# A change to a kernel

A Trainium2 kernel in Tile. Each change is traced through the code before it is run; then its result is given, and at the end why.

## The inputs

From the reference program:

~~~python
D_MODEL = 1024
BATCH = 1
SEQ = 512
DEPTH = 1
GRID_W = 64
N_HEADS = 16
HEAD_DIM = D_MODEL // N_HEADS
ATTN_WIDTH = N_HEADS * HEAD_DIM
WIN_ROWS = 8
WIN_COLS = 16
Q_COLS = 16
K_COLS = 32
N_CBLK = GRID_W // Q_COLS
LRU_WIDTH = D_MODEL
LRU_BLOCKS = 16
LRU_BLOCK = LRU_WIDTH // LRU_BLOCKS
LRU_C = 8.0
CONV_W = 4
CONV_LEFT = 2
D_FF = 2816
FFN_RES = 0.5
EPS = 1e-6
IN_WIDTH = 2 * LRU_WIDTH + 3 * ATTN_WIDTH + 2 * D_MODEL
kernel_name = 'hybrid_rglru_natten_macaron_block'
_drawn_inputs = setup_inputs
def setup_inputs(seed: int = 0) -> dict:
    key = jax.random.key(seed)
    ks = jax.random.split(key, 20)
    f32 = jnp.float32
    nrm = lambda k, shape, s: jax.random.normal(k, shape, f32) * s
    u = jax.random.uniform(ks[10], (DEPTH, 2, LRU_WIDTH), f32, minval=0.9, maxval=0.999)
    sg = u ** (1.0 / LRU_C)
    lru_lambda = jnp.log(sg) - jnp.log1p(-sg)
    return {
        'x': jax.random.normal(ks[0], (BATCH, SEQ, D_MODEL), f32),
        'norm_ffn1': 1.0 + nrm(ks[1], (DEPTH, D_MODEL), 0.02),
        'w_ffn1_gu': nrm(ks[2], (DEPTH, D_MODEL, 2 * D_FF), D_MODEL ** -0.5),
        'w_ffn1_down': nrm(ks[3], (DEPTH, D_FF, D_MODEL), D_FF ** -0.5),
        'norm_mix': 1.0 + nrm(ks[4], (DEPTH, D_MODEL), 0.02),
        'w_in': nrm(ks[5], (DEPTH, D_MODEL, IN_WIDTH), D_MODEL ** -0.5),
        'conv_w': nrm(ks[6], (DEPTH, CONV_W, LRU_WIDTH), CONV_W ** -0.5),
        'conv_b': nrm(ks[7], (DEPTH, LRU_WIDTH), 0.01),
        'lru_w_gates': nrm(ks[8], (DEPTH, 2, 2, LRU_BLOCKS, LRU_BLOCK, LRU_BLOCK), LRU_BLOCK ** -0.5),
        'lru_b_gates': nrm(ks[9], (DEPTH, 2, 2, LRU_WIDTH), 0.1),
        'lru_lambda': lru_lambda,
        'q_norm': 1.0 + nrm(ks[11], (DEPTH, HEAD_DIM), 0.02),
        'k_norm': 1.0 + nrm(ks[12], (DEPTH, HEAD_DIM), 0.02),
        'rel_pos_bias': nrm(ks[13], (DEPTH, N_HEADS, 2 * WIN_ROWS - 1, 2 * WIN_COLS - 1), 0.1),
        'w_out': nrm(ks[14], (DEPTH, D_MODEL, D_MODEL), D_MODEL ** -0.5),
        'norm_ffn2': 1.0 + nrm(ks[15], (DEPTH, D_MODEL), 0.02),
        'w_ffn2_gu': nrm(ks[16], (DEPTH, D_MODEL, 2 * D_FF), D_MODEL ** -0.5),
        'w_ffn2_down': nrm(ks[17], (DEPTH, D_FF, D_MODEL), D_FF ** -0.5),
    }
def setup_inputs(seed=0):
    import zlib
    import numpy as np
    out = dict(_drawn_inputs(seed))
    spreads = {}
    factors = {'norm_ffn1': 5.866,
     'norm_mix': 6.441,
     'lru_b_gates': 4.611,
     'q_norm': 8.0,
     'k_norm': 8.0,
     'rel_pos_bias': 26.106,
     'norm_ffn2': 24.843,
     'conv_b': 5.657}
    for name, (base, spread) in spreads.items():
        noise = np.random.default_rng([zlib.crc32(name.encode()), seed]).standard_normal(out[name].shape)
        drawn = base * np.exp(spread * noise) if base else spread * noise
        out[name] = __import__('jax').numpy.asarray(drawn.astype(out[name].dtype))
    for name, factor in factors.items():
        out[name] = (out[name] * factor).astype(out[name].dtype)
    return out
~~~

## The kernel

This version passes the check below. Parts that the changes do not touch are left out, as marked.

~~~python
from contextlib import ExitStack, nullcontext
import numpy as np
import concourse.bass as bass
import concourse.tile as tile
from concourse import mybir
from concourse._compat import with_exitstack
from concourse.masks import make_identity
F32 = mybir.dt.float32
F32R = mybir.dt.float32r
AF = mybir.ActivationFunctionType
ALU = mybir.AluOpType
PSUM = bass.MemoryType.PSUM
AX = mybir.AxisListType
P = 128
T = 512
D = 1024
KT = D // P
DFF = 2816
FT = DFF // P
NH = 16
HD = 64
EPS = 1e-6
ROWS, GW = 8, 64
NCB, QC = 4, 16
KSTART = [0, 8, 24, 40]
BIAS = [slice(0, 192), slice(192, 448), slice(192, 448), slice(448, 640)]
EDGE = {0: (((0, 1), (1, 0)), 2), 3: (((2, 1), (1, 2)), 0)}
G = 8 * ROWS
SSTART = {0: 0, 3: 32}
CONV_W = 4
C_G1, C_GM, C_G2 = 0, 8, 16
C_CW, C_CB = 24, 56
C_BG = 64
C_LAM = 96
C_QN, C_KN = 112, 113
NSMALL = 114
LEAD_W = {0: 1, 1: 1, 2: 2, 4: 4}
NLEAD = 6
NPLAIN = 4, 0
DTAIL = 3
EHALF = 5
AHEAD = 4
NWARM = 8
GB_BATCH = (range(0, 4), range(4, 6), range(6, 7), range(7, 8))
ATT_LAG = 4, 2
LRU_PLAN = [
    ("root", range(4), range(39, 47)),
    ("scan", range(4), (42, 43, 44, 46, 47, 48, 49, 50)),
    ("cut", range(8), (0, 3, 8, 13, 18, 23, 41, 45)),
    ("fetch", range(8), (0, 4, 9, 14, 19, 24, 44, 48)),
    ("gates", range(8), (2, 7, 12, 17, 22, 27, 47, 51)),
    ("decay", range(4), range(29, 37)),
    ("use", range(6), (12, 13, 17, 18, 22, 23, 27, 28, 32, 33, 37, 38)),
    ("decay", range(4, 6), range(52, 56)),
    ("root", range(4, 6), (56, 56, 57, 57)),
    ("scan", range(4, 6), range(58, 62)),
    ("use", range(6, 8), (58, 59, 62, 63)),
    ("decay", range(6, 8), (60, 61, 64, 65)),
    ("root", range(6, 8), (66, 66, 67, 67)),
    ("scan", range(6, 8), range(68, 72)),
]
RATE = {
    "xr": {"att": 0.0, "lru": 2.75},
    "t0": {"att": 0.0, "lru": 3.25},
    "t1": {"att": 0.75, "tail": 0.75, "lru": 2},
    "g": {"att": 0.7, "tail": 0.7, "lru": 1.5, "v": 0.5, "prep": 0.25},
}
@with_exitstack
def block_kernel(ctx: ExitStack, tc, a, out):
    nc = tc.nc
    const = ctx.enter_context(tc.tile_pool(name="const", bufs=1))
    wpool = ctx.enter_context(tc.tile_pool(name="wpool", bufs=3))
    xpool = ctx.enter_context(tc.tile_pool(name="xpool", bufs=1))
    big = ctx.enter_context(tc.tile_pool(name="big", bufs=1))
    tiny = ctx.enter_context(tc.tile_pool(name="tiny", bufs=2))
    acc = ctx.enter_context(tc.tile_pool(name="acc", bufs=4, space=PSUM))
    aux = ctx.enter_context(tc.tile_pool(name="aux", bufs=4, space=PSUM))
    dram = ctx.enter_context(tc.tile_pool(name="dram", bufs=1, space=bass.MemoryType.DRAM))
    uid = [0]
    mark = {}
    def nm(s):
        uid[0] += 1
        return f"{s}_{uid[0]}"
    NBIG = 43
    def big_t(dt=F32, shape=(P, T), n="b"):
        return big.tile(list(shape), dt, tag="big", bufs=NBIG, name=nm(n))
    def pair_t():
        return big.tile([P, 2, T], F32, tag="pair", bufs=4, name=nm("pair"))
    def acc_t():
        return acc.tile([P, T], F32, tag="acc", name=nm("acc"))
    def aux_t():
        return aux.tile([P, T], F32, tag="aux", name=nm("aux"))
    small = const.tile([P, NSMALL], F32, name="small")
    nc.scalar.dma_start(small, a["small"])
    xd = dram.tile([KT, P, T], F32, name="xd")
    vd = [dram.tile([ROWS, GW, T], F32, name=nm("vd")) for _ in range(2)]
    xres = [None] * KT
    ident = const.tile([P, P], F32, name="ident")
    make_identity(nc, ident)
    ones = const.tile([P, P], F32, name="ones")
    nc.vector.memset(ones, 1.0)
    for _ in range(NWARM):
        nc.tensor.matmul(aux_t()[:, :P], ones, ones, start=True, stop=True)
    warm = const.tile([P, 1], F32, name="warm")
    nc.scalar.activation(warm, ones[:, 0:1], AF.Sqrt)
    def split(raw, H, L, act=True):
        if act:
            nc.scalar.activation(H, raw, AF.Copy)
        else:
            nc.vector.tensor_copy(H, raw)
        return nc.vector.tensor_tensor(L, raw, H.bitcast(F32), ALU.subtract)
    nld = [0]
    def raw_t():
        return wpool.tile([P, 1024], F32, tag="wraw", bufs=3, name=nm("wraw"))
    def hl_t():
        return (wpool.tile([P, 1024], F32R, tag="wh", bufs=4, name=nm("wh")),
                wpool.tile([P, 1024], F32R, tag="wl", bufs=4, name=nm("wl")))
    def load_w(src, n, act=True):
        raw = raw_t()
        H, L = hl_t()
        s = slice(0, n)
        ld = nc.sync.dma_start(raw[:, s], src[:, s])
        if nld[0] < 8:
            tc.keep_in_program_order(ld)
        nld[0] += 1
        with tc.high_priority():
            split(raw[:, s], H[:, s], L[:, s], act)
        return H, L
    def mm3(ps, wh, wl, xh, xl, first, last, skip=False):
        nc.tensor.matmul(ps, wh, xh, start=first, stop=False, skip_group_check=skip)
        nc.tensor.matmul(ps, wh, xl, start=False, stop=False, skip_group_check=skip)
        mark["mm"] = nc.tensor.matmul(ps, wl, xh, start=False, stop=last, skip_group_check=skip)
    def feat_chunk(src, nk, xh, xl, ps, k0, ktot, act=True, mid=None):
        H, L = load_w(src, nk * P, act)
        for k in range(nk):
            s = slice(k * P, (k + 1) * P)
            kk = k0 + k
            mm3(ps, H[:, s], L[:, s], xh[kk], xl[kk], kk == 0, kk == ktot - 1)
            if mid is not None and k == nk // 2 - 1:
                weave(mid)
    def make_xg(gcol, tag):
        xh, xl = [], []
        for k in range(KT):
            xh.append(xpool.tile([P, T], F32R, tag=f"xh{k}", name=nm("xh")))
            xl.append(xpool.tile([P, T], F32R, tag=f"xl{k}", name=nm("xl")))
        ssum = xpool.tile([P, T], F32, tag="ssum", name=nm("ssum"))
        def one(k):
            g = small[:, gcol + k : gcol + k + 1]
            x = xres[k]
            nc.scalar.activation(xh[k], x, AF.Copy, scale=g)
            return nc.vector.scalar_tensor_tensor(xl[k], x, g, xh[k].bitcast(F32), ALU.mult, ALU.subtract)
        def square(k):
            x = xres[k]
            if k == 0:
                nc.scalar.activation(ssum, x, AF.Square)
            else:
                sq = big_t(n="xsq")
                nc.scalar.activation(sq, x, AF.Square)
                nc.vector.tensor_tensor(ssum, ssum, sq, ALU.add)
        return xh, xl, ssum, one, square
    def rstd(ssum, lead=False):
        rcol, vx = rcol_of(ssum, lead)
        return spread(rcol), rcol, vx
    def rcol_of(ssum, lead=False, prev=None):
        pc = aux_t()
        vx = tiny.tile([P, NCB], F32, tag="vx", name=nm("vx"))
        if lead:
            for j in range(NCB):
                nc.tensor.matmul(pc[:, j : j + 1], ssum[:, j * P : (j + 1) * P], ones[:, 0:1], start=True, stop=True)
            nc.vector.tensor_scalar(vx, pc[:, 0:NCB], 1.0 / D, EPS, ALU.mult, ALU.add)
        else:
            for j in range(NCB):
                mm = nc.tensor.transpose(pc[:, j * P : (j + 1) * P], ssum[:, j * P : (j + 1) * P], ident)
                if prev is not None:
                    after(mm, prev)
            nc.vector.reduce_sum(vx, pc.rearrange("p (j f) -> p j f", j=NCB), axis=AX.X)
            nc.vector.tensor_scalar(vx, vx, 1.0 / D, EPS, ALU.mult, ALU.add)
        rcol = tiny.tile([P, NCB], F32, tag="rcol", name=nm("rcol"))
# ... lines 179 to 181 left out
    def spread(rcol, r=None, prev=None):
        ps = aux_t()
        for j in range(NCB):
            mm = nc.tensor.transpose(ps[:, j * P : (j + 1) * P], rcol[:, j : j + 1].to_broadcast([P, P]), ident)
            if prev is not None:
                after(mm, prev)
        if r is None:
            r = xpool.tile([P, T], F32, tag="rstd", name=nm("rstd"))
        nc.scalar.activation(r, ps, AF.Copy)
        return r
    def after(i, prev, sync=False):
        i, prev = getattr(i, "ins", i), getattr(prev, "ins", prev)
        tc.add_manual_dep(i, prev.name, mybir.DependencyInfo(
            mybir.DependencyClass.Sync if sync else mybir.DependencyClass.NoSync, mybir.DependencyReason.DATA), reason="order")
    def hold(i):
        after(i, mark["mm"])
        return i
    def sub(out_, in0, in1, neg=False):
        if neg:
            nc.vector.scalar_tensor_tensor(out_, in0, -1.0, in1, ALU.mult, ALU.subtract)
        else:
            nc.vector.tensor_tensor(out_, in0, in1, ALU.subtract)
    FORMS = "s1", "s2", "s4", "s3"
    def make_forms(xg):
        half = T // 2
        F, S = {}, {n: [] for n in FORMS}
        def raw(n, k):
# ... lines 209 to 214 left out
            elif n == "s2":
                sub(f, F["s1", k // 2][:, k % 2], x1[:, :half], True)
            elif n == "s4":
                sub(f, F["s2", k // 2][:, k % 2], x2[:, :half], True)
            else:
                sub(f, x1[:, :half], x1[:, half:])
        def cut(n):
            H, L = (big_t(F32R, n=n, shape=(P, 2, half)) for _ in range(2))
            mark["cut", n] = split(F[n, len(S[n]) // 2], H, L)
            S[n] += [(H[:, i], L[:, i]) for i in range(2)]
        return S, raw, cut
    def strassen(src, units, A, r, hs, ahead, late=None):
        half = T // 2
        prev = {}
        line, in_line = [], late is not None
        view = lambda t: t.rearrange("p (m t) -> p m t", m=2)
        def product(ps, w, form, first, last):
            H, L = w
            for m in range(2):
                o = ps[:, m * half : (m + 1) * half]
                for k in range(4):
                    c = slice((m * 4 + k) * P, (m * 4 + k + 1) * P)
                    xh_, xl_ = A[form][k]
                    for w_, x_ in ((H, xh_), (H, xl_), (L, xh_)):
                        mm = nc.tensor.matmul(
                            o, w_[:, c], x_, start=first and m + k == 0 and w_ is H and x_ is xh_,
                            stop=m + k == 4 and w_ is L, skip_group_check=True)
                        if line:
                            after(mm, line.pop())
            if in_line:
                line.append(mm)
        def operand(raw, form=None):
            w = hl_t()
            with tc.high_priority():
                lo = split(raw, *w)
            if form is not None:
                after(lo, mark["cut", form])
            return w
        def gate(t, tok):
            rr = r[:, tok].unsqueeze(1).to_broadcast([P, 2, half])
            s_ = big_t(n="s")
            nc.vector.tensor_tensor(view(s_), view(t), rr, ALU.mult)
            nc.scalar.activation(s_, s_, AF.Silu)
            return s_
        def put(u, s_, t, tok):
            for m in range(2):
                c = slice(m * half, (m + 1) * half)
                mark["h"] = nc.vector.tensor_tensor(hs[u * 2 + m][:, tok], s_[:, c], t[:, c], ALU.mult)
        def last_product(p):
            product(p["Z"], p["w"](), "a22", False, True)
            put(p["u"], gate(p["Z"], slice(half, T)), p["u7"], slice(half, T))
        def begin(u):
            a_ = raw_t()
            nc.sync.dma_start(a_, src[u, 0])
            Z = acc_t()
            product(Z, operand(a_), "a11", True, False)
            p1 = big_t(n="p1")
            with tc.high_priority():
                nc.scalar.activation(p1, Z, AF.Copy)
            return a_, Z, p1
        def add(u, t, i):
            with tc.high_priority():
                nc.gpsimd.dma_start(t, src[u, i], accum_op=ALU.add)
        def after_sum(t, o, form=None):
            with tc.high_priority():
                i = nc.vector.tensor_tensor(t, t, o, ALU.add)
            if form is not None:
                after(i, mark["cut", "s1"])
            return operand(t, form)
        def behind(u, form):
            return form if late is not None and u == 0 else None
        begun = {u: begin(u) for u in range(2)} if late is not None else {}
        first = set(begun)
        for u in range(units):
# ... lines 289 to 298 left out
            X, Y = acc_t(), aux_t()
            hs += [big_t(n="h") for _ in range(2)]
            last = u == units - 1
            def gate1():
                product(Y, w_c, "a12", True, True)
                nc.vector.tensor_tensor(p1, p1, Y, ALU.add)
                return None if u == 0 and late is not None else gate(p1, slice(0, half))
# ... lines 306 to 335 left out
    def ffn(wgu, ws, wd, xh, xl, S, ssum, plain, res, emit_out, lead=None, end=None):
# ... lines 337 to 378 left out
        def chunk(i):
            if i in pre:
                return pre.pop(i)
            ps = acc_t()
            feat_chunk(wgu[i], KT, xh, xl, ps, 0, KT)
            return ps
# ... lines 385 to 398 left out
        A = {"a11": quarter(0, slice(0, half)), "a12": quarter(4, slice(0, half)),
             "a22": quarter(4, slice(half, T)), **S}
        order = [(q, k) for q in range(2) for k in range(FT)]
        cuts = {}
        def ahead(n):
            while len(cuts) < min(n, len(order)):
                qk = order[len(cuts)]
                cuts[qk] = big_t(F32R, n="hh"), big_t(F32R, n="hl")
                split(hs[qk[1]], *cuts[qk])
        if r is None:
            r = xpool.tile([P, T], F32, tag="rstd", name=nm("rstd"))
            late = lambda prev: rcol_of(ssum, False, prev)[0], lambda rcol, prev: spread(rcol, r, prev)
        else:
            late = None
        strassen(ws, (FT - plain) // 2, A, r, hs, lambda: ahead(AHEAD), late)
        for q in range(2):
            outs = range(q * 4, q * 4 + 4)
            for i in range(2):
                t = pair_t()
                for m in range(2):
                    nc.sync.dma_start(t[:, m], res(q * 4 + i * 2 + m))
                    xres[q * 4 + i * 2 + m] = t[:, m]
            ps = [aux_t() if q == 0 else acc_t() for _ in outs]
            ws_ = []
            def put_in(i, k, last=FT - 1):
                H, L = ws_[k // 2]
                c = slice((k % 2) * T + i * P, (k % 2) * T + (i + 1) * P)
                mm3(ps[i], H[:, c], L[:, c], *cuts[q, k], k == 0, k == last)
            def put_half(o, i, k, tok, first, last):
                H, L = ws_[k // 2]
                c = slice((k % 2) * T + i * P, (k % 2) * T + (i + 1) * P)
                mm3(o, H[:, c], L[:, c], *(t[:, tok] for t in cuts[q, k]), first, last, True)
            for j in range(FT // 2):
                ws_.append(load_w(wd[q, j], 1024))
                ahead(q * FT + 2 * j + 2 + AHEAD)
                if j < FT // 2 - DTAIL:
                    for k in (2 * j, 2 * j + 1):
                        for i in range(4):
                            put_in(i, k)
            for i, m in enumerate(outs):
                if end is not None and m == KT - 1:
                    break
                for k in range(FT - 2 * DTAIL, FT):
# ... lines 442 to 450 left out
        t, o, p2 = big_t(n="dn"), big_t(n="o"), aux_t()[:, :half]
        t0, t1 = slice(0, half), slice(half, T)
        def scaled(p, tok):
            nc.vector.scalar_tensor_tensor(t[:, tok], p, -0.5, r[:, tok], ALU.mult, ALU.mult)
        for k in range(k0, FT):
            put_half(ps[i][:, t0], i, k, t0, False, k == FT - 1)
        for k in range(k0, FT):
            put_half(p2, i, k, t1, k == k0, k == FT - 1)
        scaled(ps[i][:, t1], t1)
        nc.vector.tensor_tensor(o[:, t1], t[:, t1], x[:, t1], ALU.add)
        scaled(ps[i][:, t0], t0)
        nc.vector.tensor_tensor(o[:, t0], t[:, t0], x[:, t0], ALU.add)
        end(t0, o)
        scaled(p2, t1)
        nc.vector.tensor_tensor(o[:, t1], o[:, t1], t[:, t1], ALU.add)
        end(t1, o)
    lanes = {"att": [], "tail": [], "lru": [], "v": [], "prep": []}
    due = {"att": 0.0, "tail": 0.0, "lru": 0.0, "v": 0.0, "prep": 0.0}
    def weave(rate):
        for ln, n in rate.items():
            q = lanes[ln]
            due[ln] += n
            while due[ln] >= 1 and q:
                try:
                    next(q[0])
                    due[ln] -= 1
                except StopIteration:
                    q.pop(0)
            if not q:
                due[ln] = 0.0
    def until(ln, done):
        while lanes[ln] and not done():
            weave({ln: 1.0})
    xh, xl, ssum, one, square = make_xg(C_G1, "a")
    def load_pairs():
        for k in range(KT):
            if k % 2 == 0:
                q = pair_t()
            xres[k] = q[:, k % 2]
    load_pairs()
    def scaled(gcol, k):
        t = big_t(n="xg")
        nc.scalar.activation(t, xres[k], AF.Copy, scale=small[:, gcol + k : gcol + k + 1])
        return t
    class Forms:
        def __init__(self, gcol):
            self.gcol, self.xg = gcol, []
            self.S, self.raw, self.cut = make_forms(self.xg)
        def tile(self, k):
            self.xg.append(scaled(self.gcol, k))
            if k >= KT // 2:
                for n in FORMS:
                    self.raw(n, k - KT // 2)
        def finish(self):
            for n in FORMS:
                self.cut(n)
    forms = Forms(C_G1)
    def lead_step(k):
        square(k)
        forms.tile(k)
    def lead(k):
        tc.keep_in_program_order(nc.sync.dma_start(xres[k], a["x"][k]))
    nxt = {}
    def out1(m, ps):
        if not nxt:
            nxt["v"] = make_xg(C_GM, "b")
        nc.vector.tensor_tensor(xres[m], ps, xres[m], ALU.add)
        nxt["v"][3](m)
        nxt["v"][4](m)
        nc.sync.dma_start(xd[m], xres[m])
    ffn(a["w1gu"], a["w1s"], a["w1d"], xh, xl, forms.S, ssum, NPLAIN[0], lambda m: a["x"][m], out1,
        (lead, one, lead_step, lambda: (forms.finish(), forms.finish())))
    xh, xl, ssum = nxt["v"][:3]
    lam = small[:, C_LAM : C_LAM + 16]
    nlam = const.tile([P, 16], F32, name="nlam")
    after(nc.vector.tensor_scalar(nlam, lam, -1.0, None, ALU.mult), mark["h"])
    ab = const.tile([P, 16], F32, name="ab")
    nc.vector.tensor_tensor(ab, lam, nlam, ALU.max)
    ex = const.tile([P, 16], F32, name="ex")
    nc.scalar.activation(ex, ab, AF.Exp, scale=-1.0)
    z = const.tile([P, 16], F32, name="z")
    nc.vector.tensor_scalar(z, ex, 2.0, None, ALU.add)
    nc.vector.reciprocal(z, z)
    nc.vector.tensor_tensor(z, z, ex, ALU.mult)
    z2 = const.tile([P, 16], F32, name="z2")
    nc.vector.tensor_tensor(z2, z, z, ALU.mult)
    pol = const.tile([P, 16], F32, name="pol")
# ... lines 538 to 542 left out
    sp = const.tile([P, 16], F32, name="sp")
    nc.vector.tensor_scalar(sp, nlam, 0.0, None, ALU.max)
    nc.vector.scalar_tensor_tensor(sp, pol, 2.0, sp, ALU.mult, ALU.add)
    sp4 = const.tile([P, 16], F32, name="sp4")
    nc.vector.tensor_scalar(sp4, sp, 4.0, None, ALU.mult)
    sn8 = const.tile([P, 16], F32, name="sn8")
    nc.vector.tensor_scalar(sn8, sp, -8.0, None, ALU.mult)
    gq8 = const.tile([P, 1], F32, name="gq8")
# ... lines 551 to 553 left out
    def perm(ap):
        return ap.rearrange("p (r j c) -> p j r c", r=ROWS, j=NCB)
    def blk(ap):
        return ap.rearrange("p (j r c) -> p j r c", r=ROWS, j=NCB)
    xc = [None] * KT
    def conv(f, ps, r):
        xp = big.tile([P, T + 4], F32, tag="pt", bufs=2, name=nm("xp"))
        nc.gpsimd.memset(xp[:, 0:2], 0.0)
        nc.gpsimd.memset(xp[:, T + 2 : T + 4], 0.0)
        with tc.high_priority():
            nc.vector.tensor_tensor(perm(xp[:, 2 : T + 2]), blk(ps), blk(r), ALU.mult)
        y = big_t(n="xc")
        w = lambda k: small[:, C_CW + f * 4 + k : C_CW + f * 4 + k + 1]
        nc.scalar.activation(y, xp[:, 0:T], AF.Identity, scale=w(0), bias=small[:, C_CB + f : C_CB + f + 1])
        for k in range(1, CONV_W):
            mark["xr"] = nc.vector.scalar_tensor_tensor(y, xp[:, k : k + T], w(k), y, ALU.mult, ALU.add)
        xc[f] = y
    def lru():
        got, evicted, cuts, wts, fwd = {}, [], {}, {}, {}
        run = [None, None, None]
        def act(kind, i):
            hold(i)
            if kind == "tanh":
                kind = "exp" if run[0] == "sqrt" else run[0]
            if kind != run[0]:
                run[0], run[2] = kind, run[1]
            if run[2] is not None:
                after(i, run[2])
            run[1] = i
        def fetch(f):
            wts[f] = load_w(a["wgate"][f], 2 * P)
        def cut(f):
            cuts[f] = big_t(F32R, n="ch"), big_t(F32R, n="cl")
            split(xc[f], *cuts[f])
        def gates(f):
            ps = [[aux_t() for _ in range(2)] for _ in range(2)]
            W, X = wts.pop(f), cuts.pop(f)
            mm = None
            for d in range(2):
                c = slice(d * P, (d + 1) * P)
                for w, x in ((0, 1), (1, 0), (0, 0)):
                    for b in range(2):
                        o = slice(b * HD, (b + 1) * HD)
                        prev, mm = mm, nc.tensor.matmul(
                            ps[d][b], W[w][o, c], X[x][o], start=x == 1, stop=w + x == 0)
                        if prev is not None:
                            after(mm, prev)
                        elif evicted:
                            after(mm, evicted[-1], True)
            for d in range(2):
                q = C_BG + f * 4 + d * 2
                both = pair_t()
                for b in range(2):
                    i = nc.scalar.activation(both[:, b], ps[d][b], AF.Sigmoid, bias=small[:, q + b : q + b + 1])
                    act("sigmoid", i)
                evicted.append(i)
                r, ix = (big_t(n="gate") for _ in range(2))
                for g, t in enumerate((r, ix)):
                    for b in range(2):
                        nc.gpsimd.dma_start(t[b * HD : (b + 1) * HD], both[g * HD : (g + 1) * HD, b])
                got[f, d] = r, ix
        def use(f, d):
            r, ix = got[f, d]
            hold(nc.vector.tensor_tensor(ix, ix, xc[f], ALU.mult))
            th = big_t(n="th")
            act("tanh", nc.scalar.activation(th, r, AF.Tanh, scale=sp4[:, f * 2 + d : f * 2 + d + 1]))
            got[f, d] = r, ix, th
        def decay(f, d):
            r, ix, _ = got[f, d]
            act("exp", nc.scalar.activation(r, r, AF.Exp, scale=sn8[:, f * 2 + d : f * 2 + d + 1]))
            nc.vector.scalar_tensor_tensor(ix, r, 1.0, ix, ALU.add, ALU.mult)
        def root(f, d):
            _, ix, th = got[f, d]
            act("sqrt", nc.scalar.activation(th, th, AF.Sqrt))
            nc.vector.tensor_tensor(ix, ix, th, ALU.mult)
        def scan(f, d):
            av, ix, th = got.pop((f, d))
            if d == 0:
                fwd[f] = th
                i = hold(nc.vector.tensor_tensor_scan(th, av, ix, 0.0, ALU.mult, ALU.add))
            else:
                i = hold(nc.vector.tensor_tensor_scan(th[:, ::-1], av[:, ::-1], ix[:, ::-1], 0.0, ALU.mult, ALU.add))
            if "kl" in mark:
                after(i, mark["kl"])
            if d == 1:
                nc.vector.tensor_tensor(fwd[f], fwd[f], th, ALU.add)
                A[f] = fwd[f]
        plan = {}
        for fn, fs, steps in LRU_PLAN:
            units = list(fs) if fn in ("fetch", "cut", "gates") else [(f, d) for f in fs for d in range(2)]
            for u, step in zip(units, steps, strict=True):
                plan.setdefault(step, []).append((fn, u))
        do = dict(fetch=fetch, cut=cut, gates=gates, use=use, decay=decay, root=root, scan=scan)
        for step in range(max(plan) + 1):
            for fn, u in plan.get(step, []):
                do[fn](*(u if isinstance(u, tuple) else (u,)))
            yield
    A = [None] * KT
    rb = None
    for f in range(KT):
        ps = acc_t()
        feat_chunk(a["wxr"][f], KT, xh, xl, ps, 0, KT)
        if f == 0:
            rb, rcol, vx = rstd(ssum)
            epsv = const.tile([P, NCB], F32, name="epsv")
            nc.vector.tensor_scalar(epsv, vx, EPS, None, ALU.mult)
        conv(f, ps, rb)
        if f == 0:
            lanes["lru"].append(lru())
        weave(RATE["xr"])
    V = {}
    def tok_group(w, hf):
        pss = [acc_t() for _ in range(NCB)]
        for kp in range(4):
            H, L = load_w(a["wqkv"][w * 2 + hf, kp], 1024)
            for j in range(NCB):
                tj = slice(j * P, (j + 1) * P)
                for k in range(2):
                    kk = kp * 2 + k
                    s = slice(k * T, (k + 1) * T)
                    nc.tensor.matmul(pss[j], xh[kk][:, tj], H[:, s], start=kk == 0, stop=False)
                    nc.tensor.matmul(pss[j], xl[kk][:, tj], H[:, s], start=False, stop=False)
                    mark["mm"] = nc.tensor.matmul(pss[j], xh[kk][:, tj], L[:, s], start=False, stop=kk == KT - 1)
            if kp < 3:
                weave(RATE[phase[0]])
        return pss
    def qk_raw(w, hf, st):
        raws = []
        for ps in tok_group(w, hf):
            t = big_t(n="qk")
            with tc.high_priority():
                copy = nc.scalar.activation(t, ps, AF.Copy)
            raws.append(t)
        for j, t in enumerate(raws):
            sq = big_t(n="sq")
            after(nc.scalar.activation(sq, t, AF.Square), copy)
            nc.vector.reduce_sum(st[:, w, j, :], sq.rearrange("p (h d) -> p h d", d=HD), axis=AX.X)
        weave(RATE[phase[0]])
        return raws
    def v_get(hf):
        for j, ps in enumerate(tok_group(2, hf)):
            t = big_t(n="v")
            with tc.high_priority():
                nc.vector.tensor_scalar(t, ps, rcol[:, j : j + 1], None, ALU.mult)
            V[hf, 2 * j] = t
        for j in range(NCB):
            nc.sync.dma_start(vd[hf][:, j * QC : (j + 1) * QC, :], V[hf, 2 * j])
        lanes["v"].append(v_more(hf))
        if hf == 0:
            until("v", lambda: False)
        weave(RATE[phase[0]])
    def v_more(hf):
        for j in range(3):
            t = big_t(n="vs")
            nc.gpsimd.dma_start(t, vd[hf][:, j * QC + 8 : j * QC + 24, :])
            V[hf, 2 * j + 1] = t
            yield
        for n, (own, single) in EDGE.items():
            ta, te = big_t(n="va"), big_t(n="ve")
            nc.gpsimd.memset(te, 0.0)
            for h in range(2):
                for t, half, g in ((ta, 0, own[h][0]), (ta, 1, own[h][1]), (te, h, single)):
                    c = KSTART[n] + g * 8
                    nc.gpsimd.dma_start(
                        t[half * HD : (half + 1) * HD].rearrange("p (f h d) -> p f h d", h=2, d=HD)[:, :, h],
                        vd[hf][:, c : c + 8, :].rearrange("r c (f h d) -> r c f h d", h=2, d=HD)[:, :, :, h])
                yield
            V[hf, "own", n], V[hf, "single", n] = ta, te
    bms = {}
    def bias(g):
        for hp in range(2):
            bms[g, hp] = tiny.tile([P, 640], F32, tag="bm", bufs=4, name=nm("bm"))
            ld = nc.gpsimd.dma_start(bms[g, hp], a["rpb"][g * 2 + hp])
            if g == 0:
                after(ld, mark["xr"])
    def turn_qk(raws, st, qd):
        rq = tiny.tile([P, 2, NCB, 8], F32, tag="rq", name=nm("rq"))
        for w in range(2):
            for j in range(NCB):
                hold(nc.vector.tensor_scalar(rq[:, w, j, :], st[:, w, j, :], 1.0 / HD, epsv[:, j : j + 1],
                                             ALU.mult, ALU.add))
        hold(nc.scalar.activation(rq, rq, AF.Sqrt))
        nc.vector.reciprocal(rq, rq)
        yield
        for w in range(2):
            for j in range(NCB):
                t = raws[w][j].rearrange("p (h d) -> p h d", d=HD)
                hold(nc.vector.tensor_tensor(t, t, rq[:, w, j, :].unsqueeze(2).to_broadcast([P, 8, HD]), ALU.mult))
                t2 = big_t(n="qkt")
                nc.vector.transpose(
                    t2.rearrange("p (c f i) -> p f c i", c=NCB, i=32), raws[w][j].rearrange("p (f c i) -> p f c i", c=NCB, i=32))
                for ab in range(NCB):
                    nc.gpsimd.dma_start(
                        qd[w].rearrange("(c i) j a x -> j a i c x", c=NCB)[j, ab],
                        t2[ab * 32 : (ab + 1) * 32].rearrange("p (c x) -> p c x", c=NCB))
                if j % 2 == 1:
                    yield
    def heads(hf, qd):
        xs = {}
        def fetch(fi):
            for w in range(2):
                xs[w, fi] = big_t(n="xqk")
                nc.sync.dma_start(
                    xs[w, fi].rearrange("p (x i) -> p x i", i=32),
                    qd[w].rearrange("p j a (f i) -> f p (j a) i", i=32)[fi])
        until("prep", lambda: False)
        fetch(0)
        yield
        qk, rss, soft, PTs = {}, {}, {}, {}
        def start(fi):
            if fi < 3:
                fetch(fi + 1)
            xq, xk = (xs.pop((w, fi)).rearrange("p (j a i) -> p j a i", j=NCB, i=32) for w in range(2))
            xk = xk.rearrange("p j a (r c) -> p j a r c", r=2)
            rev = lambda t: t.rearrange("p (j t) -> p j t", j=NCB)[:, :, ::-1].rearrange("p j (a i) -> p j a i", i=32)
            rows = lambda t: t.rearrange("p (a r j c) -> p j a r c", a=NCB, r=2, j=NCB)
            qh, ql, kh, kl = (big_t(F32R, n=n) for n in ("qh", "ql", "kh", "kl"))
            hold(nc.scalar.activation(rev(qh), xq, AF.Copy, scale=gq8))
            with tc.high_priority():
                nc.vector.scalar_tensor_tensor(rev(ql), xq, gq8, rev(qh.bitcast(F32)), ALU.mult, ALU.subtract)
            hold(nc.scalar.activation(rows(kh), xk, AF.Copy))
            with tc.high_priority():
                mark["kl"] = nc.vector.tensor_tensor(rows(kl), xk, rows(kh.bitcast(F32)), ALU.subtract)
            grid = lambda t: t.rearrange("p (r c) -> p r c", r=ROWS)
            qk[fi] = qh, ql, grid(kh), grid(kl)
        def scores(fi, n2s):
            qh, ql, kh, kl = qk[fi]
            if 0 in n2s:
                rss[fi] = tiny.tile([P, 2, NCB], F32, tag="rs", name=nm("rs"))
# ... lines 783 to 799 left out
            for n2, hp in [(n2, hp) for n2 in n2s for hp in range(2)]:
# ... lines 801 to 803 left out
                nmx = tiny.tile([P, 2], F32, tag="nmx", bufs=4, name=nm("nmx"))
                parts = []
                for i in range(2):
                    n = n2 * 2 + i
                    w = BIAS[n].stop - BIAS[n].start
                    pt = soft[fi, n2][n not in EDGE][:, hp * w : (hp + 1) * w]
                    parts.append(pt)
                    so_ = so[:, i * 256 : i * 256 + w]
                    o = i * 256 + (ROWS * (KSTART[n] - SSTART[n]) if n in EDGE else 0)
                    with tc.high_priority():
                        nc.vector.tensor_tensor_reduce(
                            so_, ps[hp][:, o : o + w], bm[:, BIAS[n]],
                            -1.0, 3.0e38, ALU.add, ALU.min, nmx[:, i : i + 1])
                    if n in EDGE and hp == (n == 0):
                        pt, so_ = (t.rearrange("p (g k) -> p g k", k=G) for t in (pt, so_))
                        pt = pt[:, ::-1]
                    nc.scalar.activation(pt, so_, AF.Exp, scale=-1.0, bias=nmx[:, i : i + 1],
                                         accum_out=rs[:, hp, n : n + 1])
                nc.vector.reciprocal(rs[:, hp, n2 * 2 : n2 * 2 + 2], rs[:, hp, n2 * 2 : n2 * 2 + 2])
                for i, pt in enumerate(parts):
                    n = n2 * 2 + i
                    nc.scalar.activation(pt, pt, AF.Copy, scale=rs[:, hp, n : n + 1])
            return mm
        def ship(fi, n2):
            outer, inner = soft.pop((fi, n2))
            t = big.tile([P, NCB, 7, 32], F32, tag="pt", bufs=2, name=nm("pt"))
            sub = lambda b, n: b[:, : n * P].rearrange("p (q c i) -> p q c i", q=n, i=32)
# ... lines 831 to 833 left out
            d = dram.tile([P, NCB, 7 * 32], F32, tag="pd", bufs=4, name=nm("pd"))
            nc.sync.dma_start(d, t.rearrange("p c q i -> p c (q i)"))
            PT = big.tile([P, NCB, 7, 32], F32, tag="PT", bufs=5, name=nm("PT"))
            for j in range(4):
                q = slice(j * 32, (j + 1) * 32)
                nc.gpsimd.dma_start(PT[:, j].rearrange("p q i -> p (q i)"), d[q].rearrange("i c x -> c i x"))
            PTs[fi, n2] = PT.rearrange("p a q i -> p q a i")
        def apply(fi, behind=None):
            until("v", lambda: (hf, "own", 3) in V)
            pv = aux_t()
            for n in range(NCB):
                PT = PTs[fi, n // 2]
                for half in range(2):
# ... lines 847 to 850 left out
                    for h2 in range(2):
                        q = 4 + (1 if half else h2 * 2) if n in EDGE else h2 * 2 + half
                        mm = nc.tensor.matmul(
                            pv[h2 * HD : (h2 + 1) * HD, n * P : (n + 1) * P],
                            vt[:, (fi * 2 + h2) * HD : (fi * 2 + h2 + 1) * HD],
                            PT[:, q],
                            start=half == 0, stop=half == 1)
                        if behind is not None:
                            after(mm, behind)
                            behind = None
            at = big_t(n="att")
            with tc.high_priority():
                nc.scalar.activation(
                    at.rearrange("p (j t) -> p j t", j=NCB), pv.rearrange("p (j t) -> p j t", j=NCB)[:, :, ::-1], AF.Copy)
            att[hf * 4 + fi] = at
        units = [(fi, (n2,)) for fi in range(4) for n2 in range(2)] if hf == 0 else [(fi, (0, 1)) for fi in range(4)]
        start(0)
        yield
        LC = ATT_LAG[hf]
        for i, (fi, n2s) in enumerate(units):
            behind = scores(fi, n2s)
            if i >= LC and 1 in units[i - LC][1]:
                apply(units[i - LC][0], behind)
            for n2 in n2s:
                ship(fi, n2)
            if 0 in n2s:
                if fi < 3:
                    start(fi + 1)
                if hf * 4 + fi + 1 < KT:
                    bias(hf * 4 + fi + 1)
            if phase[0] == "g":
                yield
                if hf == 1:
                    yield
            yield
        def rest():
            for fi, n2s in units[-LC:]:
                if 1 in n2s:
                    apply(fi)
                yield
                yield
        lanes["tail"].append(rest())
    att = [None] * KT
    phase = ["t0"]
    bias(0)
    for hf in range(2):
        st = tiny.tile([P, 2, NCB, 8], F32, tag="st", name=nm("st"))
        raws = [qk_raw(0, hf, st), qk_raw(1, hf, st)]
        qd = [dram.tile([P, NCB, NCB, P], F32, tag="qd", bufs=4, name=nm("qd")) for _ in range(2)]
        v_get(hf)
        lanes["att" if hf == 0 else "prep"].append(turn_qk(raws, st, qd))
        lanes["att"].append(heads(hf, qd))
        phase[0] = "t1" if hf == 0 else "g"
    def gates(w, fs, fn, scale=1.0):
        q = [pair_t() for _ in range((len(fs) + 1) // 2)]
        for i, f in enumerate(fs):
            ps = acc_t()
            feat_chunk(a["wg3"][w * KT + f], KT, xh, xl, ps, 0, KT, f % 2 == 0, RATE[phase[0]])
            with tc.high_priority():
                nc.vector.tensor_tensor(q[i // 2][:, i % 2], ps, rb, ALU.mult)
            weave(RATE[phase[0]])
        for i, t in enumerate(q):
            n = min(2, len(fs) - 2 * i)
            nc.scalar.activation(t[:, :n], t[:, :n], fn, scale=scale)
        return [(f, q[i // 2][:, i % 2]) for i, f in enumerate(fs)]
    for w, fn, scale in ((0, AF.Gelu_apprx_tanh, 1.0), (1, AF.Tanh, 0.5)):
        for fs in (range(0, 4), range(4, 8)):
            for f, t in gates(w, fs, fn, scale):
                until("lru", lambda: A[f] is not None)
                if w == 0:
                    o = big_t(n="A")
                    nc.vector.tensor_tensor(blk(o), blk(t), perm(A[f]), ALU.mult)
                    A[f] = o
# ... lines 924 to 926 left out
    for fs in GB_BATCH:
        for f, t in gates(2, fs, AF.Tanh, 0.5):
            while att[f] is None:
                weave({"att": 1.0, "tail": 1.0})
            nc.vector.scalar_tensor_tensor(t, t, 1.0, att[f], ALU.add, ALU.mult)
            nc.vector.tensor_tensor(t, t, A[f], ALU.add)
            H = big_t(F32R, n="yh")
            L = big_t(F32R, n="yl")
            split(t, H, L)
            yh.append(H)
            yl.append(L)
    nxt = {}
    load_pairs()
    forms = Forms(C_G2)
    for m in range(KT):
        nc.sync.dma_start(xres[m], xd[m])
        ps = acc_t()
        feat_chunk(a["wout"][m], KT, yh, yl, ps, 0, KT)
        if not nxt:
            nxt["v"] = make_xg(C_G2, "c")
        with tc.high_priority() if m == KT - 1 else nullcontext():
            nc.vector.scalar_tensor_tensor(xres[m], ps, 0.5, xres[m], ALU.mult, ALU.add)
            nxt["v"][3](m)
            forms.tile(m)
            if m in (5, 7):
                forms.finish()
        nxt["v"][4](m)
        nc.sync.dma_start(xd[m], xres[m])
    xh, xl, ssum = nxt["v"][:3]
    def out2(m, ps):
        o = big_t(n="o")
        nc.vector.tensor_tensor(o, ps, xres[m], ALU.add)
        nc.sync.dma_start(out[m], o)
    ffn(None, a["w2s"], a["w2d"], xh, xl, forms.S, ssum, NPLAIN[1], lambda m: xd[m], out2,
        end=lambda tok, o: nc.sync.dma_start(out[KT - 1][:, tok], o[:, tok]))
def layouts(inp):
    f = lambda n: np.asarray(inp[n])
# ... lines 964 to 967 left out
    def feat(w):
        k, n = w.shape
        return con(w.reshape(k // P, P, n // P, P).transpose(2, 1, 0, 3)).reshape(n // P, P, k)
# ... lines 971 to 981 left out
    o["wxr"] = feat(w[:, 0])
    o["wg3"] = np.concatenate([feat(w[:, c]) for c in (1, 5, 6)], 0)
    qkv = w[:, 2:5].reshape(4, 2, P, 3, 2, T)
    o["wqkv"] = con(qkv.transpose(3, 4, 0, 2, 1, 5)).reshape(6, 4, P, 2 * T)
# ... lines 986 to 990 left out
    o["small"] = con(np.concatenate([
# ... lines 992 to 994 left out
        np.tile(f("q_norm")[0], 2)[:, None], np.tile(f("k_norm")[0], 2)[:, None]], 1))
    rp = f("rel_pos_bias")[0]
    kinds = []
    for n in (0, 1, 3):
        w, g = (24, 8) if n in EDGE else (2 * QC, QC)
        t = np.full((NH, ROWS, QC, w // g, ROWS, g), -1.0e30, rp.dtype)
        for p in range(QC):
            c = n * QC + QC - 1 - p
            cs = min(max(c - 8, 0), GW - 16)
            for k in range(cs, cs + 16):
                kg, kc = divmod(k - KSTART[n], g)
                for r in range(ROWS):
                    t[:, r, p, kg, :, kc] = rp[:, r : r + ROWS, k - c + 15]
        kinds.append(t.reshape(NH, P, ROWS * w))
    o["rpb"] = con(np.concatenate(kinds, 2))
    return o
def kernel(**inputs):
# ... lines 1012 to 1015 left out
    aps = {
        n: nc.dram_tensor(n, v.shape, mybir.dt.from_np(v.dtype), kind="ExternalInput").ap()
        for n, v in arrays.items()
    }
    out = nc.dram_tensor("out", (KT, P, T), F32, kind="ExternalOutput").ap()
# ... lines 1021 to 1026 left out
~~~

## The check

Each version is built for the chip and then run in the instruction-level simulator with its race detector on. The run must end, and the outputs must be finite and agree with the reference within bounds. A version can fail by a data race, a semaphore race, a deadlock, NaN or inf, wrong values, a read of memory that it has not written, or a refusal by the build. The simulator fills memory that was never written with NaN and refuses most reads of bytes that still belong to an earlier tile. Tile gives a tile its slot at its first write; tiles of one tag take their slots in the order in which the code first writes them, while other ready work may be reordered; a deadlock over slots is found when the kernel is built.

## Change 1, to the kernel above

~~~diff
--- before.py
+++ after.py
@@ -61,9 +61,9 @@
 ]
 RATE = {
     "xr": {"att": 0.0, "lru": 2.75},
-    "t0": {"att": 0.0, "lru": 3.25},
-    "t1": {"att": 0.75, "tail": 0.75, "lru": 2},
-    "g": {"att": 0.7, "tail": 0.7, "lru": 1.5, "v": 0.5, "prep": 0.25},
+    "t0": {"att": 0.0, "lru": 3, "prep": 1.25},
+    "t1": {"att": 0.75, "tail": 0.75, "lru": 2, "prep": 1.25},
+    "g": {"att": 0.7, "tail": 0.7, "lru": 1.5, "v": 0.5, "prep": 1.25},
 }
 @with_exitstack
 def block_kernel(ctx: ExitStack, tc, a, out):
@@ -81,7 +81,7 @@
     def nm(s):
         uid[0] += 1
         return f"{s}_{uid[0]}"
-    NBIG = 43
+    NBIG = 39
     def big_t(dt=F32, shape=(P, T), n="b"):
         return big.tile(list(shape), dt, tag="big", bufs=NBIG, name=nm(n))
     def pair_t():
@@ -583,7 +583,7 @@
         def fetch(f):
             wts[f] = load_w(a["wgate"][f], 2 * P)
         def cut(f):
-            cuts[f] = big_t(F32R, n="ch"), big_t(F32R, n="cl")
+            cuts[f] = tuple(big.tile([P, T], F32R, tag="PT", bufs=5, name=nm(n)) for n in ("ch", "cl"))
             split(xc[f], *cuts[f])
         def gates(f):
             ps = [[aux_t() for _ in range(2)] for _ in range(2)]
@@ -685,7 +685,7 @@
                 copy = nc.scalar.activation(t, ps, AF.Copy)
             raws.append(t)
         for j, t in enumerate(raws):
-            sq = big_t(n="sq")
+            sq = big.tile([P, T], F32, tag="pt", bufs=2, name=nm("sq"))
             after(nc.scalar.activation(sq, t, AF.Square), copy)
             nc.vector.reduce_sum(st[:, w, j, :], sq.rearrange("p (h d) -> p h d", d=HD), axis=AX.X)
         weave(RATE[phase[0]])
@@ -726,7 +726,7 @@
             ld = nc.gpsimd.dma_start(bms[g, hp], a["rpb"][g * 2 + hp])
             if g == 0:
                 after(ld, mark["xr"])
-    def turn_qk(raws, st, qd):
+    def turn_qk(raws, st, qd, ahead):
         rq = tiny.tile([P, 2, NCB, 8], F32, tag="rq", name=nm("rq"))
         for w in range(2):
             for j in range(NCB):
@@ -735,35 +735,36 @@
         hold(nc.scalar.activation(rq, rq, AF.Sqrt))
         nc.vector.reciprocal(rq, rq)
         yield
-        for w in range(2):
-            for j in range(NCB):
+        for j in range(NCB):
+            t2 = pair_t().rearrange("p a b -> p (a b)")
+            for w in range(2):
                 t = raws[w][j].rearrange("p (h d) -> p h d", d=HD)
                 hold(nc.vector.tensor_tensor(t, t, rq[:, w, j, :].unsqueeze(2).to_broadcast([P, 8, HD]), ALU.mult))
-                t2 = big_t(n="qkt")
                 nc.vector.transpose(
-                    t2.rearrange("p (c f i) -> p f c i", c=NCB, i=32), raws[w][j].rearrange("p (f c i) -> p f c i", c=NCB, i=32))
-                for ab in range(NCB):
-                    nc.gpsimd.dma_start(
-                        qd[w].rearrange("(c i) j a x -> j a i c x", c=NCB)[j, ab],
-                        t2[ab * 32 : (ab + 1) * 32].rearrange("p (c x) -> p c x", c=NCB))
-                if j % 2 == 1:
-                    yield
+                    t2.rearrange("p (c f w i) -> p w f c i", c=NCB, f=4, w=2)[:, w],
+                    raws[w][j].rearrange("p (f c i) -> p f c i", c=NCB, i=32))
+            nc.sync.dma_start(qd[j], t2)
+            yield
+        if ahead:
+            fetch(qd, 0)
+    xs = {}
+    def fetch(qd, fi):
+        t = xs[fi] = big.tile([P, NCB * NCB, 2, 32], F32, tag="xqk", bufs=2, name=nm("xqk"))
+        for c in range(NCB):
+            nc.sync.dma_start(
+                t[c * 32 : (c + 1) * 32].rearrange("p g w i -> p g (w i)"),
+                qd.rearrange("j (a i) c f x -> c f i (j a) x", a=NCB)[c, fi])
     def heads(hf, qd):
-        xs = {}
-        def fetch(fi):
-            for w in range(2):
-                xs[w, fi] = big_t(n="xqk")
-                nc.sync.dma_start(
-                    xs[w, fi].rearrange("p (x i) -> p x i", i=32),
-                    qd[w].rearrange("p j a (f i) -> f p (j a) i", i=32)[fi])
         until("prep", lambda: False)
-        fetch(0)
-        yield
+        if 0 not in xs:
+            fetch(qd, 0)
+            yield
         qk, rss, soft, PTs = {}, {}, {}, {}
         def start(fi):
             if fi < 3:
-                fetch(fi + 1)
-            xq, xk = (xs.pop((w, fi)).rearrange("p (j a i) -> p j a i", j=NCB, i=32) for w in range(2))
+                fetch(qd, fi + 1)
+            x = xs.pop(fi).rearrange("p (j a) w i -> p w j a i", j=NCB)
+            xq, xk = x[:, 0], x[:, 1]
             xk = xk.rearrange("p j a (r c) -> p j a r c", r=2)
             rev = lambda t: t.rearrange("p (j t) -> p j t", j=NCB)[:, :, ::-1].rearrange("p j (a i) -> p j a i", i=32)
             rows = lambda t: t.rearrange("p (a r j c) -> p j a r c", a=NCB, r=2, j=NCB)
@@ -896,16 +897,16 @@
     for hf in range(2):
         st = tiny.tile([P, 2, NCB, 8], F32, tag="st", name=nm("st"))
         raws = [qk_raw(0, hf, st), qk_raw(1, hf, st)]
-        qd = [dram.tile([P, NCB, NCB, P], F32, tag="qd", bufs=4, name=nm("qd")) for _ in range(2)]
+        qd = dram.tile([NCB, P, NCB, 4, 64], F32, tag="qd", bufs=2, name=nm("qd"))
+        lanes["prep"].append(turn_qk(raws, st, qd, hf == 0))
         v_get(hf)
-        lanes["att" if hf == 0 else "prep"].append(turn_qk(raws, st, qd))
         lanes["att"].append(heads(hf, qd))
         phase[0] = "t1" if hf == 0 else "g"
     def gates(w, fs, fn, scale=1.0):
         q = [pair_t() for _ in range((len(fs) + 1) // 2)]
         for i, f in enumerate(fs):
             ps = acc_t()
-            feat_chunk(a["wg3"][w * KT + f], KT, xh, xl, ps, 0, KT, f % 2 == 0, RATE[phase[0]])
+            feat_chunk(a["wg3"][w * KT + f], KT, xh, xl, ps, 0, KT, True, RATE[phase[0]])
             with tc.high_priority():
                 nc.vector.tensor_tensor(q[i // 2][:, i % 2], ps, rb, ALU.mult)
             weave(RATE[phase[0]])
~~~

### Trace

1. The diff, hunk by hunk.
- RATE: "lru" 3.25 to 3 in t0; "prep" lane woven at 1.25 in t0, t1, g.
- NBIG 43 to 39 (tag "big").
- `cut`: ch, cl move from "big" to tag "PT" (bufs=5).
- `qk_raw`: sq moves from "big" to tag "pt" (bufs=2).
- `turn_qk`: loop j outer, w inner; t2 is a "pair" tile holding q and k; one `nc.sync` store to `qd[j]`; optional `fetch(qd, 0)`.
- `fetch`, `xs` move outward; new tag "xqk" (bufs=2, [P,16,2,32]); four loads per fetch.
- `heads`/`start`: conditional fetch, new views xq, xk.
- `qd` becomes one DRAM tile [4,P,4,4,64]; `turn_qk` joins "prep" before `v_get`.
- `gates`: act argument always True, so the H copy runs on ScalarE.

2. Does the layout survive? Old: raws partition = (ab, x') token, free = (f c i). The DVE transposes 32×32 blocks only (the Trainium skill, "VectorE: DVE Perf Modes"), so t2[(ab,i), c, f, x'] = raws[(ab,x'), f, c, i]. The old store and load left xs[(c i), (j a), x'] for chunk fi.
New: out view `p (c f w i) -> p w f c i` at `[:, w]` is [p,f,c,32] with steps f=64, c=256; 4·4·2·32 = 1024 = size of a pair tile. So t2[(a,i), c, f, (w x')]. `qd[j]` is [P,4,4,64] = [(a i), c, f, (w x')], the same order, 1024 elements per partition. The load view `j (a i) c f x -> c f i (j a) x` at [c, fi] gives [32,16,64]; merging (j a) needs step j = 4·step a: j step 128·1024, a step 32·1024, which holds. It lands on partitions c·32..c·32+31 as [i,(j a),(w x')]. Check c=2, fi=1, i=5, j=3, a=0: partition 69 gets feature f=1,c=2,i=5, i.e. 128+69, as before. `x[:, 0]` is [p,j,a,i] with w=0 = q. The mapping is identical.

3. Operand legality. xq: steps j 256, a 64, i 1, three free dims. xk: j,a,r,c four free dims; formerly j 128, a 32, r 16, c 1, now j 256, a 64, r 16, c 1. (j a) still merges on the input side, while `rows(kh)` was already 4-D. The SBUF side of each fetch takes partitions from dim 0, with runs of 256 B; 32·16 = 512 descriptors, far from 65,535. No cast: F32 to F32 on sync.

4. Name shadowing. The outer `fetch(qd, fi)` is defined after `lru`, whose `do = dict(fetch=fetch, ...)` binds its own inner `fetch`. `ahead` is a parameter here. Closed by scope.

5. Is qd written before it is read? hf=0: `turn_qk` is appended, then `v_get(0)` weaves 3 times in `tok_group` and once at the end: due 1.25, 1.5, 1.75, 2.0 gives 1+1+1+2 = 5 next calls, i.e. the rq stage and j=0..3. The sixth call, at the first t1 weave, runs `fetch(qd, 0)`. In that weave "att" comes first with due 0.75 < 1, so heads has not started; "prep" fetches, raises StopIteration. `until("prep", lambda: False)` closes it on any count. `0 in xs`, so heads(0) goes straight to `start(0)`.
`st` is complete: both `qk_raw` calls return before the append.
hf=1: ahead is False; heads(1) drains "prep", and xs is empty since heads(0) popped 0..3 in `start`. It fetches itself. Tile orders the DRAM tile's writes before reads, qd being a pool tile.

6. Nested weaving. `until("prep")` within heads calls `weave({"prep": 1.0})`; `turn_qk` does not weave, so no generator is re-entered.

7. "xqk" slots, bufs=2. Order: x0, x1 (start 0), x2 (start 1) needs x0 released by the four ops of `start(0)`, traced earlier; x3 needs x1, read inside `start(1)` just after fetch. fetch(2) in start(1) takes x0's slot, not x1's. The next half's x0 waits for x2. Each wait points at readers that do not depend on it. These fetches sit on the sync queue beside weight loads; readers of x0 need four "big" slots and `hold` on an earlier matmul, all earlier in trace order.

8. "PT" tag shared by cuts and PT. cut(f) is at steps 0,3,8,13,18,23,41,45, gates(f) at 2,7,12,17,22,27,47,51. Through f=5 at most 2–4 tiles live. cut 6 (41), cut 7 (45) are live together until 47: 4 tiles, 2 until 51. LRU progress: xr 8·2.75 = 22 steps; t0 has 12 weaves ·3 = 36, total 58 before t1. All cuts and gates (≤51) are traced by the end of t0, before any `ship` writes PT. Step 41 falls at weave 7, step 51 at weave 10. Peak 4 ≤ 5. Slot size is PT's 896 floats against 512; no growth.

9. "pt" tag for sq. Each sq is written, then read by `reduce_sum` directly. xp tiles are done after conv; ship's t is read by the DMA to d right after. `after(Square, copy)` orders behind the last PSUM copy, which needs only a "big" slot. No cycle visible; ship's transposes (831–833) are left out.

10. "pair" tag, bufs=4. t2 is released by its own store. In t0 the LRU `both` tiles are released by gpsimd DMAs into r, ix; gates 6, 7 precede weave 10, t2 begins at weave 10. For hf=1: appended before `v_get(1)` under t1: three weaves give 3 calls, the end weave 2 more, so j=0..3 are traced before `gates()` holds its two q pairs. The xres pairs were last read by `one`, `square` and the xd store. At most a few live.

11. "big" peak under 39. At `v_get(0)`: raws 8; LRU at steps 49–58: A[0..3] 4, got for f=4,5 12, xc 6,7 2, r/ix for f=6,7 8; total 34. V adds 4 at the end of `tok_group`: 38 if raws all remain, but three prep calls have run (rq, j=0, j=1), freeing 4 raws: 34. `v_more` adds 7 (41 naive)? Count: raws 4, LRU 26, V 4 = 34, plus 7 = 41 before the final weave traces j=2,3. Check the LRU term: after 11 weaves, 22+33 = 55 steps; f=4,5 hold r, ix, th each, 12; f=6,7 have 8; A 4; xc 4,5 died at use (32–38); xc 6,7 live, 2. The total 41 exceeds 39 in trace order.

12. Is that a deadlock? Tile may reorder other ready work. The last `v_more` tiles wait for slots; j=2,3 of `turn_qk` free 4 raws and need a "pair" slot, rq, and `hold` on the last `tok_group` matmul, none of which needs a new "big" tile. They can run first, giving 37 ≤ 39. The final weave's scan steps start at 58 and only free tiles. In the old code the same point held 8 raws with 58 steps: 8+26+4+7 = 45 > 43, relieved only by scans at 58+, which confirms that trace-order excess is resolved by reordering. The FFN phases also use "big": 22 hs plus 8 forms, cuts and temporaries; those lines are partly left out, and their peak against 39 cannot be summed.

13. Space: "big" loses 4·2 KiB = 8 KiB; "xqk" adds 2·4 KiB = 8 KiB. Net zero per partition.

14. `act=True` only moves the copy to ScalarE, a path `split` already contains.

15. Weighing. Layout, first reads and space close. The remaining risk is a slot deadlock on "big" at 39, around `v_more(0)` or in the FFN, found at build; the visible case resolves by reordering. The riskiest new access is the fetch from `qd`, closed by `until("prep", lambda: False)` and fetch's place after the j loop. A pass is expected, with deadlock the likeliest failure.

Verdict before the run: it passes the check (chance of passing: 62 in 100).

### Result

The version deadlocked.

~~~text
DeadlockException: Deadlock detected!
Tile bm_949_5382 (needed by I-5383, InstDMACopy from kernel.py::726) is waiting for a slot of tag 'bm' of pool 'tiny' (bufs=4); all of that tag's slots are held by bm_710_4218, bm_711_4220, bm_896_5144, bm_897_5146.
Tile th_767_4471 (needed by I-4472, InstActivation from kernel.py::619) is waiting for a slot of tag 'big' of pool 'big' (bufs=39); all of that tag's slots are held by gate_615_3809, gate_616_3810, gate_618_3818, gate_619_3819, gate_636_3893, gate_637_3894, gate_639_3902, gate_640_3903, gate_663_4017, gate_664_4018, gate_666_4026, gate_667_4027, gate_692_4147, gate_693_4148, gate_695_4156, gate_696_4157, gate_725_4276, gate_726_4277, gate_728_4285, gate_729_4286, gate_745_4356, gate_746_4357, gate_748_4365, gate_749_4366, qk_758_4441, qk_759_4443, qk_760_4445, qk_761_4447, th_668_4033, th_677_ [cut]
Tile acc_802_4662 (needed by I-4672, InstMatmult from kernel.py::674) is waiting for a slot of tag 'acc' of pool 'acc' (bufs=4); all of that tag's slots are held by acc_768_4473, acc_769_4474, acc_770_4475, acc_771_4476.
Tile wh_842_4870 (needed by I-4873, InstActivation from kernel.py::108) is waiting for a slot of tag 'wh' of pool 'wpool' (bufs=4); all of that tag's slots are held by wh_807_4667, wh_820_4738, wh_824_4755, wh_838_4828.
Tile wraw_876_5056 (needed by I-5059, InstDMACopy from kernel.py::122) is waiting for a slot of tag 'wraw' of pool 'wpool' (bufs=3); all of that tag's slots are held by wraw_841_4869, wraw_862_4962, wraw_868_5006.
If the tiles on a line above must be live at the same time, raise bufs= for their tag or give some of them another tag.
  line 1022, in kernel: with tile.TileContext(nc) as tc:
~~~

## Why change 1 failed

Another version passed the same check. Against the failing version:

~~~diff
--- before.py
+++ after.py
@@ -615,7 +615,10 @@
         def use(f, d):
             r, ix = got[f, d]
             hold(nc.vector.tensor_tensor(ix, ix, xc[f], ALU.mult))
-            th = big_t(n="th")
+            if d == 1 and f < 4:
+                th = big.tile([P, T], F32, name=nm("th"), **(dict(tag="xqk", bufs=2) if f < 2 else dict(tag="PT", bufs=5)))
+            else:
+                th = big_t(n="th")
             act("tanh", nc.scalar.activation(th, r, AF.Tanh, scale=sp4[:, f * 2 + d : f * 2 + d + 1]))
             got[f, d] = r, ix, th
         def decay(f, d):
~~~

The fault is a slot cycle on tag "big" after `NBIG = 39`. Counting names from qk_758 on, th_767 is `th = big_t(n="th")` in `use(4, 1)`, LRU step 33. The holders are 24 gate tiles (f=0..5), 4 q raws and 9 earlier `th`, which makes 37. The list is cut; the last two are likely `xc[6]` and `xc[7]`.

The deciding rule comes from the check: tiles of one tag are first written in code order. None of the holders can be released:
- Gates and `th` tiles go no earlier than `scan`, which follows `root`. In `act`, `after(i, run[2])` puts the first Sqrt behind the Tanh of `use(5, 1)`, whose `th` is written after th_767.
- The q raws wait for `turn_qk`, which needs `st` from the k raws, later "big" tiles.
- `xc[6]` and `xc[7]` wait for gates not yet allocated.

Reaching `root` needs 24+12+4+2 = 42 slots. The old kernel had the same lines and was protected by `NBIG = 43`. The acc line follows: acc_768 to acc_771 await copies into k raws. The wh, wraw and bm lines likely queue behind it.

The repair's `if d == 1 and f < 4` moves four `th` tiles to "xqk" and "PT", so the need falls to 38. That cures the shortage.

On a chip. The build stops while the instructions are being ordered, so no program exists and nothing reaches a chip.

The trace in hindsight. Step 11 counted "big" at one point only: "At `v_get(0)`: raws 8; LRU at steps 49–58". It assumed the peak lay there. No step counted "big" at LRU steps 33–38. `LRU_PLAN` shows six `gates` by step 27, twelve `use` by step 38, and no `scan` before 42. With four q raws and two `xc`, that is 42 against 39.

Step 12 generalised that "trace-order excess is resolved by reordering" without reading `act`, whose `after(i, run[2])` keeps `root` from running early. Its 41-tile excess at `v_more` is untouched by the repair, and that version builds, so it was no fault.

Smaller errors:
- Step 12's "final weave's scan steps start at 58" is false: that weave runs steps 55–57.
- Step 10's "gates 6, 7 precede weave 10" is false: `gates(7)` at step 51 falls inside weave 10.
- Step 11's "steps 49–58" is false: the four weaves of `v_get(0)` run steps 46–57.
- Step 12's "58 steps" for the old code is false: eleven weaves at 3.25 give 35 steps, so 22+35 = 57.

To carry over. When a change lowers `bufs` of a shared tag, count the live tiles at every allocation in each woven schedule, not at one guessed peak. Count a release as able to run early only after checking that manual `after` edges do not put it behind a later tile of that tag.
